# A change to a kernel

A Trainium2 kernel in Tile. Each change is traced through the code before it is run; then its result is given, and at the end why.

## The inputs

From the reference program:

~~~python
D_MODEL = 2048
BATCH = 1
SEQ = 256
DEPTH = 1
DEC_BATCH = 1
DEC_SEQ = 1024
PAST_LEN = 128
N_MEM = 256
D_MIX = D_MODEL
EPS = 1e-6
SSD_WIDTH = D_MIX // 2
SSD_HEAD_DIM = 64
SSD_HEADS = SSD_WIDTH // SSD_HEAD_DIM
SSD_GROUPS = 2
SSD_STATE = 128
SSD_CHUNK = 128
D_CONV = 5
CONV_CH = SSD_WIDTH + 2 * SSD_GROUPS * SSD_STATE
DT_MIN = 1e-3
DT_MAX = 1e-1
ATT_WIDTH = D_MIX // 4
ATT_HEAD_DIM = 64
ATT_HEADS = ATT_WIDTH // ATT_HEAD_DIM
ATT_KV_HEADS = 2
WINDOW = 128
BLOCK = 128
MEM_WIDTH = D_MIX - SSD_WIDTH - ATT_WIDTH
MEM_HEADS = 4
MEM_HEAD_DIM = MEM_WIDTH // MEM_HEADS
IN_SIZES = (CONV_CH, SSD_WIDTH, 2 * SSD_HEADS,
            ATT_HEADS * ATT_HEAD_DIM, ATT_KV_HEADS * ATT_HEAD_DIM, ATT_KV_HEADS * ATT_HEAD_DIM, ATT_WIDTH,
            MEM_WIDTH, MEM_WIDTH)
D_IN = sum(IN_SIZES)
kernel_name = 'hymba_bidir_ssd_swa_mem_encoder'
_drawn_inputs = setup_inputs
def setup_inputs(seed: int = 0) -> dict:
    key = jax.random.key(seed)
    ks = jax.random.split(key, 24)
    f32 = jnp.float32
    def nrm(k, shape, scale):
        return jax.random.normal(k, shape, f32) * scale
    u = jax.random.uniform(ks[8], (DEPTH, 2, SSD_HEADS), f32)
    dt0 = jnp.exp(u * (math.log(DT_MAX) - math.log(DT_MIN)) + math.log(DT_MIN))
    return {
        'x_prompt': nrm(ks[0], (BATCH, SEQ, D_MODEL), 1.0),
        'x_sample': nrm(ks[1], (DEC_BATCH, DEC_SEQ, D_MODEL), 1.0),
        'mem_prompt': nrm(ks[2], (BATCH, N_MEM, D_MODEL), 1.0),
        'mem_sample': nrm(ks[3], (DEC_BATCH, N_MEM, D_MODEL), 1.0),
        'norm_g': 1.0 + nrm(ks[4], (DEPTH, D_MODEL), 0.02),
        'w_in': nrm(ks[5], (DEPTH, D_MODEL, D_IN), D_MODEL ** -0.5),
        'conv_w': nrm(ks[6], (DEPTH, D_CONV, CONV_CH), D_CONV ** -0.5),
        'conv_b': nrm(ks[7], (DEPTH, CONV_CH), 0.02),
        'dt_bias': dt0 + jnp.log(-jnp.expm1(-dt0)),
        'a_log': jnp.log(jax.random.uniform(ks[9], (DEPTH, 2, SSD_HEADS), f32, minval=1.0, maxval=16.0)),
        'd_skip': 1.0 + nrm(ks[10], (DEPTH, SSD_HEADS), 0.02),
        'ssd_norm_g': 1.0 + nrm(ks[11], (DEPTH, SSD_WIDTH), 0.02),
        'q_norm_g': 1.0 + nrm(ks[12], (DEPTH, ATT_HEAD_DIM), 0.02),
        'k_norm_g': 1.0 + nrm(ks[13], (DEPTH, ATT_HEAD_DIM), 0.02),
        'sink': nrm(ks[14], (DEPTH, ATT_HEADS), 0.5),
        'mem_norm_g': 1.0 + nrm(ks[15], (DEPTH, D_MODEL), 0.02),
        'w_mem_kv': nrm(ks[16], (DEPTH, D_MODEL, 2 * MEM_WIDTH), D_MODEL ** -0.5),
        'mq_norm_g': 1.0 + nrm(ks[17], (DEPTH, MEM_HEAD_DIM), 0.02),
        'mk_norm_g': 1.0 + nrm(ks[18], (DEPTH, MEM_HEAD_DIM), 0.02),
        'w_out': nrm(ks[19], (DEPTH, D_MIX, D_MODEL), D_MIX ** -0.5),
    }
def setup_inputs(seed=0):
    import zlib
    import numpy as np
    out = dict(_drawn_inputs(seed))
    spreads = {}
    factors = {'norm_g': 3.399,
     'conv_b': 2.924,
     'd_skip': 8.0,
     'ssd_norm_g': 4.785,
     'q_norm_g': 8.0,
     'k_norm_g': 8.0,
     'sink': 8.0,
     'mem_norm_g': 8.0,
     'mq_norm_g': 8.0,
     'mk_norm_g': 8.0}
    for name, (base, spread) in spreads.items():
        noise = np.random.default_rng([zlib.crc32(name.encode()), seed]).standard_normal(out[name].shape)
        drawn = base * np.exp(spread * noise) if base else spread * noise
        out[name] = __import__('jax').numpy.asarray(drawn.astype(out[name].dtype))
    for name, factor in factors.items():
        out[name] = (out[name] * factor).astype(out[name].dtype)
    return out
~~~

## The kernel

This version passes the check below. Parts that the changes do not touch are left out, as marked.

~~~python
import math
from collections import deque
from contextlib import ExitStack
import concourse.bass as bass
import concourse.tile as tile
from concourse import mybir
from concourse.masks import make_identity
from concourse._compat import with_exitstack
F32 = mybir.dt.float32
F32R = mybir.dt.float32r
BF16 = mybir.dt.bfloat16
I32 = mybir.dt.int32
U32 = mybir.dt.uint32
AF = mybir.ActivationFunctionType
ALU = mybir.AluOpType
AX = mybir.AxisListType
P = 128
D = 2048
KT = D // P
NT = 10
NS = 8
EPS = 1e-6
HP = (30, 100, 100)
MR = ((1.75, 0), (1.75, 0))
SCR = 1024
CH, WB, RB, WA, WBB = 4, 3, 4, 5, 4
RBB = 3
RATES = ({'kv': (2.0, 1.0), 'z1': (3.0, 1.6)},
         {'kv': (1.4, 1.5), 'x': (2.1, 2.15), 'q': (2.2, 2.5), 'za': (2.05, 2.5), 'z0': (2.0, 2.6),
          'z1': (1.9, 2.65), 'mq': (1.9, 2.8), 'zm': (1.9, 2.85), 'o': (1.95, 1.9)})
FAR = 1e30
UNITS = (0, 8, 1, 9, 2, 10, 3, 11, 4, 12, 5, 13, 6, 7)
PAIRS = ('za0', 'za1', 'zm0', 'zm1', 'y0', 'y1', 'm0', 'm1', 'x0', 'x1', 'x2', 'x3', 'x4', 'x5')
C_X, C_Z, C_DT, C_Q, C_K, C_V, C_ZA, C_MQ, C_ZM = 0, 1536, 2560, 2592, 3104, 3232, 3360, 3872, 4384
R_G, R_MG, R_SG, R_CB, R_CW, R_N = 0, 16, 32, 40, 52, 112
# ... lines 36 to 42 left out
):
    nc = tc.nc
    V, A, G, T, S = nc.vector, nc.scalar, nc.gpsimd, nc.tensor, nc.sync
    x_prompt, x_sample, mem_prompt, mem_sample = x_prompt[0], x_sample[0], mem_prompt[0], mem_sample[0]
    def xrow(t):
        return x_sample[t * P:(t + 1) * P] if t < NS else x_prompt[(t - NS) * P:(t - NS + 1) * P]
    def mrow(i):
        return mem_sample[i * P:(i + 1) * P] if i < 2 else mem_prompt[(i - 2) * P:(i - 1) * P]
    cp = ctx.enter_context(tc.tile_pool(name="cp", bufs=1))
    xp = ctx.enter_context(tc.tile_pool(name="xp", bufs=1))
    wp = ctx.enter_context(tc.tile_pool(name="wp", bufs=3))
    rp = ctx.enter_context(tc.tile_pool(name="rp", bufs=2))
    ev = ctx.enter_context(tc.tile_pool(name="ev", bufs=2))
    sm = ctx.enter_context(tc.tile_pool(name="sm", bufs=2))
    early, beside = ExitStack(), ExitStack()
    fin = early.enter_context(tc.tile_pool(name="early", bufs=1))
    acc = ctx.enter_context(tc.tile_pool(name="acc", bufs=5, space=bass.MemoryType.PSUM))
    mix = ctx.enter_context(tc.tile_pool(name="mix", bufs=3, space=bass.MemoryType.PSUM))
    dr = ctx.enter_context(tc.tile_pool(name="dr", bufs=1, space=bass.MemoryType.DRAM))
    def const(shape, name, dtype=F32):
        return cp.tile(shape, dtype, tag=name, name=name)
    def lconst(shape, name, dtype=F32):
        return cl.tile(shape, dtype, tag=name, name=name)
    def psum(name):
        return mix.tile([P, 512], F32, tag="mix", name=name)
# ... lines 68 to 74 left out
    whole = rp.tile([P, 640], F32, tag="ch", name="whole", bufs=CH)[:, :P]
# ... lines 76 to 80 left out
    def dram(shape, name):
        return dr.tile(shape, F32, tag=name, name=name)
# ... lines 83 to 97 left out
    def rsqrt(dst, src, scale, n):
        G.tensor_scalar(out=dst, in0=src, scalar1=scale, scalar2=EPS, op0=ALU.mult, op1=ALU.add)
        G.tensor_tensor(out=dst, in0=dst, in1=mhalf[:, :n], op=ALU.pow)
    def hv(ap, n=8):
        return ap.rearrange("p (h d) -> p h d", h=n)
    def hb(ap, n, d):
        return ap.unsqueeze(2).broadcast_to([P, n, d])
# ... lines 105 to 107 left out
    def queue(lane, fn, ts):
        for t in ts:
            lanes[lane].append(((fn.__name__, t), fn(t)))
    marks = []
    def step(lane):
        name, gen = lane[0]
        try:
            with ExitStack() as st:
                for ins in marks:
                    st.enter_context(tc.issue_after(ins))
                next(gen)
        except StopIteration:
            lane.popleft()
            done.add(name)
    owed = [0.0, 0.0]
    def pump(rates):
        for i in range(2):
            owed[i] = owed[i] + rates[i] if lanes[i] else 0.0
        while max(owed) >= 1:
            i = turn[0] ^ 1
            i = turn[0] = i if owed[i] >= 1 else i ^ 1
            owed[i] -= 1
            if lanes[i]:
                step(lanes[i])
    def need(fn, ts):
        for t in ts:
            while (fn.__name__, t) not in done:
                step(next(x for x in lanes if any(nm == (fn.__name__, t) for nm, _ in x)))
# ... lines 136 to 138 left out
    def new_quad(q):
        cur["H", q] = xp.tile([P, 4, 640], F32R, tag=f"xH{q}", name=f"xH{q}")
        cur["L", q] = xp.tile([P, 4, 640], F32R, tag=f"xL{q}", name=f"xL{q}")
    def fill_direct(q, j, src, gain=None, n=640, norm=False):
        ch = rp.tile([P, 640], F32, tag="ch", name="chd", bufs=CH)[:, :n]
# ... lines 144 to 158 left out
    def wsplit(raw, h, l):
        a = A.activation(h, raw, AF.Copy)
        b = V.tensor_sub(l, raw, h.bitcast(F32))
        marks[:] = a.ins, b.ins
    def w_laid(src, n):
        def load(k, raw):
            S.dma_start(raw, src[k])
        return load, n
    def laid_in(name):
        o, n, tok_ = W_AT[name]
        flat = w_in_laid[o:o + D * n]
        return flat.rearrange("(k p c) -> k p c", p=P, c=n if tok_ else 512)
    def w_in_rows(name):
        return w_laid(laid_in(name), W_AT[name][1])
    def w_mem_rows(c):
        return w_laid(w_mem_laid[c], 512)
    def w_out_rows(c):
        return w_laid(w_out_laid[c], 512)
    TURNED = [4 * q + m for q in (0, 2, 1, 3) for m in range(4)]
    PAIRED = [k + 8 * i for k in range(8) for i in range(2)]
    def block_tok(w, nt, evac, before_last=None, feats=range(KT), places=range(KT)):
        load, n = w
        ps = [acc.tile([P, 512], F32, tag="acc", name="acc") for _ in range(nt)]
        hls = {}
        for k in range(KT):
            raw = wp.tile([P, 512], F32, tag="wraw", name="wraw", bufs=RB)
            load(feats[k], raw[:, :n])
            with tc.high_priority(offset=HP[2]):
                h = wp.tile([P, 512], F32R, tag="wh", name="wh", bufs=WB)
                l = wp.tile([P, 512], F32R, tag="wl", name="wl", bufs=WB)
                wsplit(raw[:, :n], h[:, :n], l[:, :n])
            hls[k] = h, l
            if k == KT - 2:
                continue
            if k == KT - 1 and before_last is not None:
                before_last(k)
            for t in range(nt):
# ... lines 196 to 209 left out
    def block_feat(name, evac):
        ps = [[acc.tile([P, 512], F32, tag="acc", name="acc") for _ in range(2)] for _ in range(2)]
        src = laid_in(name)
        hls = {}
        for kk in range(KT // 2):
            raw = wp.tile([P, 512], F32, tag="wraw", name="wraw", bufs=RB)
            S.dma_start(raw, src[kk])
            with tc.high_priority(offset=HP[2]):
                h = wp.tile([P, 2, 256], F32R, tag="wh", name="wh", bufs=WB)
                l = wp.tile([P, 2, 256], F32R, tag="wl", name="wl", bufs=WB)
# ... lines 220 to 224 left out
            for kks in ([(kk - 1, kk)] if tail else [(kk,)]):
                for f in range(2):
                    for k in [2 * x + j for x in kks for j in range(2)]:
                        q, m = divmod(k, 4)
                        sh, sl = [x[:, k % 2, f * P:(f + 1) * P] for x in hls[k // 2]]
                        for half in range(2):
# ... lines 231 to 234 left out
                            T.matmul(o, sl, cur["H", q][:, m, c], start=False, stop=(k == KT - 1))
                    if tail and f == 0:
                        with tc.high_priority(offset=HP[1]):
                            evac(0, ps[0])
# ... lines 239 to 242 left out
    def ev_gate(c, base):
        def f(i, ps):
            z = ev.tile([P, 512], F32, tag="evt" if i % 2 else "evu", name="zs")
            A.activation(z, ps, AF.Tanh, scale=0.5)
            V.scalar_tensor_tensor(out=z, in0=z, scalar=1.0, in1=ps, op0=ALU.add, op1=ALU.mult)
            S.dma_start(z_d[c][base + i], z)
        return f
    def ev_gateT(c, grp, f0):
        def f(fc, ps):
            z = ev.tile([P, 640], F32, tag="evu", name="zs")
            for b in range(2):
                zb, p = z[:, b * 320:b * 320 + 320], ps[b][:, :320]
                A.activation(zb, p, AF.Tanh, scale=0.5)
                V.scalar_tensor_tensor(out=zb, in0=zb, scalar=1.0, in1=p, op0=ALU.add, op1=ALU.mult)
            S.dma_start(zT_d[c][grp][:, f0 + fc, :], z)
        return f
    def ev_raw(dst, base):
        def f(i, ps):
            z = ev.tile([P, 512], F32, tag="evt" if i % 2 else "evu", name="qs")
            A.activation(z, ps, AF.Copy)
            S.dma_start(dst[base + i], z)
        return f
    def ev_dtkv(base):
        def f(i, ps):
            t = base + i
            r = ev.tile([P, P], F32, tag="evt" if i % 2 else "evu", name="kraw")
            A.activation(r, ps[:, 32:160], AF.Copy)
            S.dma_start(k_d[t], r)
            V.tensor_add(dt_all[:, t, :], ps[:, :32], dtb)
            V.tensor_copy(v_all[:, i + (2 if base else 0), :], ps[:, 160:288])
        return f
    left = deque()
    def some_left():
        with ExitStack() as st:
            for ins in marks:
                st.enter_context(tc.issue_after(ins))
            left.popleft()()
    def conv_work(grp, fc, u):
# ... lines 281 to 283 left out
        def first_tap():
            c.append(ev.tile([P, 650], F32, tag="evt", name="c")[:, :n])
            A.activation(c[0], u[:, :n], AF.Identity, scale=cw[0], bias=vec[:, R_CB + fc:R_CB + fc + 1])
        def tap(k):
            if grp == 0 and k == 2:
                V.tensor_copy(carry[:, fc, :], u[:, 638:642])
            V.scalar_tensor_tensor(out=c[0], in0=u[:, k:k + n], scalar=cw[k], in1=c[0], op0=ALU.mult, op1=ALU.add)
        def silu():
            A.activation(u[:, :n], c[0], AF.Tanh)
        def last():
            V.scalar_tensor_tensor(out=u[:, :n], in0=u[:, :n], scalar=1.0, in1=c[0], op0=ALU.add, op1=ALU.mult)
            if grp == 0:
                S.dma_start(xbc_d[fc, :, 0:638], u[:, :638])
            else:
                S.dma_start(xbc_d[fc, :, 638:1024], u[:, :386])
                S.dma_start(xbc_d[fc, :, 1024:1280], u[:, 390:646])
        return [first_tap] + [lambda k=k: tap(k) for k in range(1, 5)] + [silu, last]
    def conv_two(a, b):
        def both(f, g):
            def h():
                f()
                g()
            return h
        return a[:4] + [both(a[4], b[0]), both(a[5], b[1]), a[6]] + b[2:]
    def ev_conv(grp, f0):
        us = []
        def f(fc, ps):
            fc = f0 + fc
            u = ev.tile([P, 650], F32, tag="evu", name="u")
            V.tensor_copy(u[:, 0:4], carry[:, fc, :])
            V.memset(u[:, 388:392], 0.0)
            V.memset(u[:, 648:650], 0.0)
            A.activation(u[:, 4:324], ps[0][:, :320], AF.Copy)
            A.activation(u[:, 324:388], ps[1][:, :64], AF.Copy)
            A.activation(u[:, 392:648], ps[1][:, 64:320], AF.Copy)
            us.append(u)
            if len(us) == 2:
                left.extend(conv_two(*[conv_work(grp, f0 + i, us[i]) for i in range(2)]))
        return f
    def ev_out(c0):
        def f(t, ps):
            if t in (0, 3):
                yt = rp.tile([P, 640], F32, tag="ch", name="yt", bufs=CH)[:, :512]
            else:
                yt = ev.tile([P, 512], F32, tag="evt" if t == 2 else "evu", name="yt")
            S.dma_start(yt, xrow(t)[:, c0:c0 + 512])
            V.tensor_add(yt, ps, yt)
            S.dma_start(y_first[t * P:(t + 1) * P, c0:c0 + 512], yt)
        return f
    def w2(name):
        return mp.tile([P, 512], F32, tag="wa", name=name, bufs=WA)
    def ev_mk(i, ps):
        kr = ev.tile([P, 512], F32, tag="evt" if i % 2 else "evu", name="mkr")
        A.activation(kr, ps, AF.Copy)
        S.dma_start(mr_d[i], kr)
    def ev_mv(i, ps):
        o = ev.tile([P, 512], F32, tag="evt" if i % 2 else "evu", name="mvo")
        A.activation(o, ps, AF.Copy)
        S.dma_start(mv_d[:, i, :], o)
    def mk_prep(i):
# ... lines 344 to 347 left out
        ss = sm.tile([P, 4], F32, tag="s4", name="ss", bufs=4)
        sq = w2("sq")
        rm = rx[:, 10 + i:11 + i]
        A.activation(sq, kr, AF.Square, scale=rm)
        V.reduce_sum(out=ss, in_=hv(sq, 4), axis=AX.X)
        r = sm.tile([P, 4], F32, tag="s4", name="r", bufs=4)
# ... lines 354 to 372 left out
    def mem_values(b):
        S.dma_start(mv, mv_d[:, 2 * b:2 * b + 2, :])
        yield
        yield
        for a in range(2):
            V.tensor_scalar(out=mv[:, a, :], in0=mv[:, a, :], scalar1=rx[:, 10 + 2 * b + a:11 + 2 * b + a],
                            scalar2=None, op0=ALU.mult)
        yield
    def mem_swap(_):
        for b in range(2):
            k = w2("mki")
            S.dma_start(hv(k, 2), mk_d[:, 2 * b:2 * b + 2, :])
            hh = mkH[:, 2 * b:2 * b + 2, :]
            A.activation(hh, hv(k, 2), AF.Copy)
            V.tensor_sub(mkL[:, 2 * b:2 * b + 2, :], hv(k, 2), hh.bitcast(F32))
        yield
    def k_prep(t):
# ... lines 390 to 392 left out
        ss = sm.tile([P, 2], F32, tag="s2", name="kss", bufs=4)
# ... lines 394 to 396 left out
        rr = sm.tile([P, 2], F32, tag="s2", name="krr", bufs=4)
# ... lines 398 to 402 left out
        kh = mp.tile([P, 4, 2, 64], F32R, tag="wa", name="kh", bufs=WA)
# ... lines 404 to 418 left out
    def kv_shift():
        V.tensor_copy(kT[:, :, 0:2 * P], kT[:, :, 3 * P:5 * P].bitcast(F32))
        V.tensor_copy(kL[:, :, 0:2 * P], kL[:, :, 3 * P:5 * P].bitcast(F32))
        V.tensor_copy(v_all[:, 0:2, :], v_all[:, 3:5, :])
    def dt_prep(t0):
# ... lines 424 to 426 left out
        t6 = (t0 + 1) % 6
        wj, dd = [a[:, t6:t6 + 5, :].rearrange("p t h -> p (t h)") for a in (wj_all, dd_all)]
        t5 = lambda a: a.rearrange("p (t h) -> p t h", t=5)
        x = flat(dt_all)
        e, s = [mp.tile([P, 512], F32, tag="xs", name=n, bufs=2)[:, :160] for n in "es"]
        w, l = [mp.tile([P, 512], F32, tag="ya", name=n, bufs=2)[:, :160] for n in "wl"]
        V.scalar_tensor_tensor(out=e, in0=x, scalar=-1.0, in1=x, op0=ALU.mult, op1=ALU.min)
        A.activation(e, e, AF.Exp)
        V.tensor_scalar(out=s, in0=e, scalar1=2.0, scalar2=None, op0=ALU.add)
        V.reciprocal(out=s, in_=s)
# ... lines 437 to 461 left out
        T.matmul(ps[:, 160:320], ones, da, start=True, stop=True)
        ac = wb("ac", shape=(P, 512))
        A.activation(ac[:, :320], ps[:, :320], AF.Copy)
        for _ in range(2):
            A.activation(s, l, AF.Exp)
            d = da
            V.tensor_sub(d, w, s)
# ... lines 469 to 471 left out
            V.scalar_tensor_tensor(out=l, in0=d, scalar=2.0, in1=l, op0=ALU.mult, op1=ALU.add)
        A.activation(flat(eacs_all), ac[:, 0:160], AF.Exp)
        A.activation(flat(cd_all), ac[:, 160:320], AF.Exp)
        V.tensor_sub(wj, l, ac[:, 0:160])
        V.tensor_add(dd, wj, ac[:, 160:320])
        A.activation(dd, dd, AF.Exp)
        yield
        ps = psum("pact")
        T.transpose(ps[:, :P], ac[:, 0:128], ident)
        T.transpose(ps[:32, P:2 * P], ac[:, 128:160], ident)
        acT = wb("acT", shape=(P, 512))
        A.activation(acT[:, :P], ps[:, :P], AF.Copy)
        A.activation(acT[:32, P:2 * P], ps[:32, P:2 * P], AF.Copy)
# ... lines 485 to 487 left out
    def attn(t):
# ... lines 489 to 501 left out
        ss = sm.tile([P, 8], F32, tag="s8", name="qss", bufs=4)
        V.reduce_sum(out=ss, in_=hv(sq), axis=AX.X)
        r = sm.tile([P, 8], F32, tag="s8", name="qr", bufs=4)
# ... lines 505 to 512 left out
        for b in range(2):
            qh = mp.tile([P, 4, 2, 64], F32R, tag="wa", name="qh", bufs=WA)
# ... lines 515 to 522 left out
            o = mp.tile([P, 512], F32R, tag="qT", name="qT", bufs=2)
# ... lines 524 to 530 left out
        def scores(rr):
            lg = mp.tile([P, 2, 385], F32, tag="lg", name="lg", bufs=2)
            G.tensor_copy(lg[:, :, nk:nk + 1], ns8[:, rr, :].unsqueeze(2))
            nm = sm.tile([P, 2], F32, tag="m2", name="nm", bufs=10)
# ... lines 535 to 542 left out
            den = sm.tile([P, 2], F32, tag="m2", name="den", bufs=10)
            for kv in range(2):
                A.activation(lg[:, kv, :nk + 1], lg[:, kv, :nk + 1], AF.Exp, scale=-1.0, bias=nm[:, kv:kv + 1],
                             accum_out=den[:, kv:kv + 1])
            V.reciprocal(out=den, in_=den)
# ... lines 548 to 551 left out
        def turn_(rr):
            lg = state_.pop(rr)
            if rr % 2 == 0:
                state_["pT"] = mp.tile([P, 2, 2, 384], F32, tag="pT", name="pT", bufs=1)
            pT = state_["pT"]
            for kv in range(2):
                pt = psum("ppt")
                for a in range(na):
                    T.transpose(pt[:, a * P:(a + 1) * P], lg[:, kv, a * P:(a + 1) * P], ident)
                A.activation(pT[:, kv, rr % 2, :nk], pt[:, :nk], AF.Copy)
        oT = w2("oT")
        def values(half):
            pT = state_.pop("pT")
            po = psum("po")
            for a in range(na):
                for kv in range(2):
                    T.matmul(hv(po[kv * 64:kv * 64 + 64, :2 * P], 2), v_all[:, s0 + a, kv * 64:kv * 64 + 64],
                             pT[:, kv, :, a * P:(a + 1) * P], start=(a == 0), stop=(a == na - 1))
            c = slice(half * 2 * P, (half + 1) * 2 * P)
            V.tensor_mul(oT[:, c], po[:, :2 * P], z[:, c])
# ... lines 572 to 594 left out
    def mem_attn(t):
        grp, ti = divmod(t, 5)
        tc_ = slice(ti * P, (ti + 1) * P)
        qr = mp.tile([P, 512], F32R, tag="wa", name="mq", bufs=WA)
# ... lines 599 to 604 left out
        def turned():
            ps = psum("pmq")
            for h in range(4):
                T.transpose(ps[:, h * P:(h + 1) * P].bitcast(F32R), qr[:, h * P:(h + 1) * P], identr)
            return ps
# ... lines 610 to 612 left out
        ss = sm.tile([P, 4], F32, tag="s4", name="mss", bufs=4)
        V.reduce_sum(out=ss, in_=hv(sq, 4), axis=AX.X)
        r = sm.tile([P, 4], F32, tag="s4", name="mr", bufs=4)
# ... lines 616 to 618 left out
        qh = mp.tile([P, 512], F32R, tag="qT", name="mqh", bufs=2)
        A.activation(qh, feat_, AF.Copy)
        ql = mp.tile([P, 512], F32R, tag="qT", name="mql", bufs=2)
# ... lines 622 to 627 left out
        def scores(hp):
# ... lines 629 to 636 left out
            m = sm.tile([P, 2], F32, tag="m2", name="mm", bufs=10)
            V.reduce_max(out=m, in_=hv(ps, 2), axis=AX.X)
            V.scalar_tensor_tensor(out=m, in0=m, scalar=-1.0, in1=r[:, 2 * hp:2 * hp + 2], op0=ALU.mult, op1=ALU.mult)
            pr = mp.tile([P, 512], F32, tag="lg", name="mpr", bufs=2)
            den = sm.tile([P, 2], F32, tag="m2", name="mden", bufs=10)
            for j in range(2):
                A.activation(pr[:, j * 256:(j + 1) * 256], ps[:, j * 256:(j + 1) * 256], AF.Exp,
                             scale=r[:, 2 * hp + j:2 * hp + j + 1], bias=m[:, j:j + 1], accum_out=den[:, j:j + 1])
            V.reciprocal(out=den, in_=den)
            for j in range(2):
# ... lines 647 to 650 left out
        def turn_(hp):
            pr = st_[hp]
            pt = psum("pmt")
            for a in range(4):
                T.transpose(pt[:, a * P:(a + 1) * P], pr[:, a * P:(a + 1) * P], ident)
            if hp == 0:
                st_["pT"] = mp.tile([P, 2, 768], F32, tag="pT", name="mpT", bufs=1)
            pT = st_["pT"][:, hp, :512]
            A.activation(pT, pt, AF.Copy)
            st_[hp] = pT
        oT = w2("moT")
        def values(hp):
            pT = st_.pop(hp)
            po = psum("pmo")
            for j in range(2):
                h = 2 * hp + j
                for a in range(2):
                    T.matmul(po[:, j * P:(j + 1) * P], mv[:, a, h * P:(h + 1) * P],
                             pT[:, (2 * j + a) * P:(2 * j + a + 1) * P], start=(a == 0), stop=(a == 1))
            c = slice(hp * 256, (hp + 1) * 256)
            V.tensor_mul(oT[:, c], po[:, :256], z[:, c])
# ... lines 672 to 685 left out
    def wb(name, dtype=F32, shape=(P, 512)):
        return mp.tile(list(shape), dtype, tag="wb", name=name, bufs=WBB)
    def ssd_up(t):
# ... lines 689 to 691 left out
        bcr = mp.tile([P, 4, P], F32R, tag="bc", name="bc", bufs=1)
# ... lines 693 to 695 left out
        for g in range(2):
            x = wb("xc", F32R, shape=(P, 4, P))
            S.dma_start(x.bitcast(F32), xbc_d[4 * g:4 * g + 4, :, tok].rearrange("f p c -> p f c"))
            xc.append(x)
# ... lines 700 to 705 left out
        bth = mp.tile([P, 2, P], F32R, tag="btok", name="bth", bufs=1)
        btl = mp.tile([P, 2, P], F32R, tag="btl", name="btl", bufs=1)
        V.tensor_copy(bth, hv(ps[:, 256:512], 2))
        V.tensor_sub(btl, hv(ps[:, 256:512], 2), bth.bitcast(F32))
        cb = mp.tile([P, 2, P], F32, tag="cb", name="cb", bufs=1)
        A.activation(cb, hv(ps[:, :256], 2), AF.Copy)
        yield
        cd2 = wb("cd2", shape=(P, 2, P))
        V.tensor_mul(cd2, cb, ident.unsqueeze(1).broadcast_to([P, 2, P]))
        cbd = sm.tile([P, 2], F32, tag="s2", name="cbd", bufs=4)
        V.reduce_sum(out=cbd, in_=cd2, axis=AX.X)
        dco = sm.tile([P, 16], F32, tag="dco", name="dco", bufs=2)
# ... lines 718 to 721 left out
        mts = {}
        rows_ = {}
        def rows(q):
            rf = mp.tile([P, 512], F32, tag="rf", name="rf", bufs=2)
            mt = mp.tile([P, 512], F32, tag="rb", name="rb", bufs=RBB)
            r0 = 32 * (t % 5) + 4 * q
            for d, r in enumerate((rf, mt)):
                S.dma_start(r, ac_d[t // 5][r0 + 16 * d:r0 + 16 * d + 4, :]
                            .rearrange("h c -> (h c)").partition_broadcast(P))
            rows_[q] = rf, mt
        xsT = []
        for g in range(2):
# ... lines 734 to 736 left out
            xt = mp.tile([P, 512], F32, tag="xs", name="xs", bufs=2)
# ... lines 738 to 740 left out
        def into(ps, g, h, l):
            T.matmul(ps, bth[:, g, :], h, start=True, stop=False)
            T.matmul(ps, bth[:, g, :], l, start=False, stop=False)
            T.matmul(ps, btl[:, g, :], h, start=False, stop=True)
        ya = []
        for g in range(2):
            c = slice(g * 512, (g + 1) * 512)
            a = mp.tile([P, 512], F32, tag="ya", name="ya", bufs=2)
            ya.append(a)
            rows(g)
            if not last:
                xf = wb("xf")
                V.tensor_mul(hv(xf), hv(xsT[g]), hb(dd_all[:, (t + 1) % 6, 8 * g:8 * g + 8], 8, 64))
                fh = wb("fh", F32R)
                A.activation(fh, xf, AF.Copy)
            if not first:
                pf = psum("pyf")
                T.matmul(pf, bc[:, 2 + g, :], state[:, c], start=True, stop=True)
                V.tensor_mul(hv(a), hv(pf), hb(eacs_all[:, t, 8 * g:8 * g + 8], 8, 64))
            yield
            if not last:
                fl = wb("fl", F32R)
                V.tensor_sub(fl, xf, fh.bitcast(F32))
            if not first:
                xb = wb("xb")
                V.tensor_mul(hv(xb), hv(xsT[g]), hb(dd_all[:, (t + 1) % 6, 16 + 8 * g:24 + 8 * g], 8, 64))
                bh = wb("bh", F32R)
                A.activation(bh, xb, AF.Copy)
            yield
            if not last:
                ps = psum("pst")
                into(ps, g, fh, fl)
                if t == 0 and g == 0:
                    need(mk_prep, range(4))
                if first:
                    V.tensor_copy(state[:, c], ps)
                else:
                    V.tensor_mul(hv(state[:, c]), hv(state[:, c]), hb(cd_all[:, t, 8 * g:8 * g + 8], 8, 64))
                    V.tensor_add(state[:, c], state[:, c], ps)
                yield
            if not first:
                bl = wb("bl", F32R)
                V.tensor_sub(bl, xb, bh.bitcast(F32))
                yield
                ps = psum("pst")
                into(ps, g, bh, bl)
                st = wb("st")
                A.activation(st, ps, AF.Copy)
                S.dma_start(sb_d[t][:, c], st)
                yield
        def expo(q):
            for d, r in enumerate(rows_[q]):
                for j in range(4):
                    c = slice(j * P, (j + 1) * P)
                    h = 16 * d + 4 * q + j
                    A.activation(r[:, c], r[:, c], AF.Identity, bias=wj_all[:, (t + 1) % 6, h:h + 1])
        def choose(q):
            rf, mt = rows_[q]
            V.copy_predicated(hv(mt, 4), upper.bitcast(U32).unsqueeze(1).broadcast_to([P, 4, P]), hv(rf, 4))
            A.activation(mt, mt, AF.Exp)
        def weights(q):
            mt = rows_.pop(q)[1]
            V.tensor_mul(hv(mt, 4), hv(mt, 4), cb[:, q // 2, :].unsqueeze(1).broadcast_to([P, 4, P]))
            mts[q] = mt
        def diag(g):
            py = psum("py")
            for h in range(8):
                mt = mts[2 * g + h // 4]
                T.matmul(py[:, h * 64:h * 64 + 64], mt[:, (h % 4) * P:(h % 4 + 1) * P],
                         xsT[g][:, h * 64:h * 64 + 64], start=True, stop=True)
            sk = wb("sk") if not first else ya[g]
            V.tensor_mul(hv(sk), hv(xsT[g]), hb(dco[:, 8 * g:8 * g + 8], 8, 64))
            if not first:
                V.tensor_add(ya[g], ya[g], sk)
            V.tensor_add(ya[g], ya[g], py)
            S.dma_start(yp_d[t][:, g * 512:(g + 1) * 512], ya[g])
        expo(0)
        yield
        yield
        yield
        choose(0)
        expo(1)
        rows(2)
        yield
        yield
        yield
        weights(0)
        choose(1)
        yield
        expo(2)
        yield
        weights(1)
        yield
        diag(0)
        choose(2)
        rows(3)
        yield
        yield
        yield
        weights(2)
        yield
        expo(3)
        yield
        yield
        choose(3)
        yield
        weights(3)
        yield
        yield
        diag(1)
        yield
    last_y = {}
    def norm_ssd():
        if "y" in last_y:
            t, ys, rs = last_y.pop("y")
            for g in range(2):
                V.tensor_scalar(out=ys[g], in0=ys[g], scalar1=rs[:, g:g + 1], scalar2=None, op0=ALU.mult)
                last_y[g] = t, ys[g]
    def turn_ssd(g):
        if g in last_y:
            t, y = last_y.pop(g)
            ps = psum("pr")
            for j in range(4):
                T.transpose(ps[:, j * P:(j + 1) * P], y[:, j * P:(j + 1) * P], ident)
            o = mp.tile([P, 512], F32, tag="rb", name="so", bufs=RBB)
            A.activation(o, ps, AF.Copy)
            S.dma_start(oT_d[2 + g][t // 5][:, :, t % 5 * P:(t % 5 + 1) * P], hv(o, 4))
    def ssd_down(t):
        first = t in (0, NS)
        last = t in (NS - 1, NT - 1)
        tok = slice(t * P, (t + 1) * P)
        ss = sm.tile([P, 2], F32, tag="s2", name="yss", bufs=4)
        if not last:
            cc = mp.tile([P, 2, P], F32, tag="btok", name="cc", bufs=1)
            S.dma_start(cc, xbc_d[10:12, :, tok].rearrange("f p c -> p f c"))
        ld = []
        for g in range(2):
            c = slice(g * 512, (g + 1) * 512)
            y = mp.tile([P, 512], F32, tag="ya" if t % 2 else "rf", name="yd", bufs=2)
            S.dma_start(y, yp_d[t][:, c])
            if g == 0 and t < 5:
                z = mp.tile([P, 512], F32R, tag="xs", name="zd", bufs=2)
                S.dma_start(hv(z.bitcast(F32), 4), yT_d[:, :, tok])
            else:
                z = mp.tile([P, 512], F32, tag="xs", name="zd", bufs=2)
                S.dma_start(z, z_d[g][t])
            st = None
            if not first:
                st = state[:, c] if last else wb("st2")
                S.dma_start(st, sb_d[t][:, c])
            ld.append((y, z, st))
        yield
        yield
        yield
        norm_ssd()
        yield
        for g in range(2):
            c = slice(g * 512, (g + 1) * 512)
            y, z, st = ld[g]
            if g == 0 and t < 5:
                zr, z = z, psum("pz")
                for j in range(4):
                    T.transpose(z[:, j * P:(j + 1) * P].bitcast(F32R), zr[:, j * P:(j + 1) * P], identr)
            if not last:
                pf = psum("pyb")
                T.matmul(pf, cc[:, g, :], state[:, c], start=True, stop=True)
                y2 = wb("y3")
                V.tensor_mul(hv(y2), hv(pf), hb(eacs_all[:, t, 16 + 8 * g:24 + 8 * g], 8, 64))
                V.tensor_add(y, y, y2)
            V.tensor_mul(y, y, z)
            A.activation(z, y, AF.Square, scale=0.5, accum_out=ss[:, g:g + 1])
            if not first and not last:
                V.tensor_mul(hv(state[:, c]), hv(state[:, c]), hb(cd_all[:, t, 16 + 8 * g:24 + 8 * g], 8, 64))
                V.tensor_add(state[:, c], state[:, c], st)
            yield
            turn_ssd(g)
            if g == 0:
                yield
        rs = sm.tile([P, 2], F32, tag="s2", name="yrs", bufs=4)
        rsqrt(rs, ss, 1.0 / 512, 2)
        G.tensor_scalar(out=rs, in0=rs, scalar1=0.5, scalar2=None, op0=ALU.mult)
        last_y["y"] = t, [x[0] for x in ld], rs
        yield
        if first:
            for _ in range(3):
                yield
            norm_ssd()
            yield
            yield
            for g in range(2):
                turn_ssd(g)
                yield
    seven = {1: (0, 0, 0), 2: (0, 1, 5), 6: (1, 1, 2), 5: (1, 0, 1), 3: (1, 2, 6), 7: (0, 3, 3), 4: (0, 2, 4)}
    raw, sums, rows = {}, {}, {}
    def seven_load(k):
        q, j = divmod(k, 4)
        raw[k] = [rp.tile([P, 640], F32, tag="ch", name=n, bufs=CH) for n in ("ra", "rb_")]
        S.dma_start(raw[k][0], oT_d[q][1][:, j, :])
        S.dma_start(raw[k][1], oT_d[2 + q][1][:, j, :])
    def seven_sums(k):
        a, b = raw[k]
        A.activation(b, b, AF.Copy, scale=vec[:, R_SG + k:R_SG + k + 1])
        a, b = hv(a, 2), hv(b, 2)
        t, u = sums[k] = [fin.tile([P, 2, 320], F32, tag="tt", name="tt", bufs=4) for _ in range(2)]
        for o, x, y in ((t[:, 0], a[:, 1], a[:, 0]), (u[:, 0], b[:, 1], a[:, 1]), (t[:, 1], b[:, 1], t[:, 0]),
                        (u[:, 1], b[:, 0], t[:, 1])):
            V.tensor_sub(o, x, y)
    def in_two(k, c, src):
        h, l = [x[:, c] for x in rows[k]]
        A.activation(h, src, AF.Copy)
        V.tensor_sub(l, src, h.bitcast(F32))
    def seven_rows(k):
        if k < 4:
            rows[k] = [fin.tile([P, 7, 320], F32R, tag=f"{n}{k}", name=n, bufs=1) for n in ("rH", "rL")]
        else:
            rows[k] = [xp.tile([P, 8, 320], F32R, tag=f"x{n}{k - 4}", name=f"r{n}") for n in "HL"]
        a, b = raw.pop(k)
        in_two(k, slice(0, 1), hv(a, 2)[:, 0:1])
        in_two(k, slice(5, 7), hv(b, 2))
    def seven_split(k, i):
        in_two(k, slice(1 + 2 * i, 3 + 2 * i), sums[k][i])
# ... lines 962 to 968 left out
    def beside_step(j):
        with ExitStack() as st:
            for ins in marks:
                st.enter_context(tc.issue_after(ins))
            for f, *args in sorted(plan.get(j, ()), key=lambda x: (x[0] is seven_load, x[1])):
                f(*args)
    def ev_pair(u):
        r0, r1 = [ev.tile([P, 2, 320], F32, tag=n, name="yr") for n in ("evt", "evu")]
        w = rp.tile([P, 2, 320], F32, tag="ch", name="yu", bufs=CH)
        rows_ = [slice(c, c + P) for c in (u * P, D // 2 + u * P)]
        for r, c in zip((r0, r1), rows_):
            S.dma_start(r, hv(x_turned[1, c, :], 2))
        def add(out, ps, x):
            V.tensor_tensor(out=out, in0=ps, in1=x, op=ALU.add)
        def f(p, ps):
# ... lines 984 to 994 left out
            elif p == 3:
                add(r0[:, 1], ps, r0[:, 1])
                S.dma_start(hv(y_turned[rows_[0], :], 2), r0)
            elif p == 7:
                add(r1, ps.unsqueeze(1).broadcast_to([P, 2, 320]), r1)
                S.dma_start(y_turned[rows_[1], 320:], r1[:, 1])
            else:
                add(r1[:, 0], ps, r1[:, 0])
                S.dma_start(y_turned[rows_[1], :320], r1[:, 0])
        return f
    ahead = []
    def weight_sums(src, i):
        if i >= 8 * src.shape[0]:
            return
        if i == 0 and src is w_in_pairs:
            raw = fin.tile([P, 512], F32, tag="xst", name="wraw0")
        elif i == 1 and src is w_in_pairs:
            raw = ev.tile([P, 512], F32, tag="evt", name="wraw1")
        else:
            raw = wp.tile([P, 512], F32, tag="wraw", name="wraw", bufs=RB)
        S.dma_start(raw, src[i // 8, i % 8])
        with tc.high_priority(offset=HP[2]):
            sums = fin.tile([P, 384], F32, tag="ws", name="ws", bufs=3)
# ... lines 1018 to 1023 left out
    def block_pair(src, u, rows_of, begin, lead=1):
        ps = {p: (acc.tile([P, 512], F32, tag="acc", name="acc") if i < 5 else psum("accm"))[:, :320]
              for i, p in enumerate(seven)}
        parts = {}
        for k in range(8):
            weight_sums(src, 8 * u + k + lead)
            with tc.high_priority(offset=HP[2]):
                raw, sums = ahead.pop(0)
                h = [wp.tile([P, 512], F32R, tag="wh", name="wh", bufs=WB),
                     fin.tile([P, 384], F32R, tag="sh", name="sh", bufs=3)]
                l = [wp.tile([P, 512], F32R, tag="wl", name="wl", bufs=WB),
                     fin.tile([P, 384], F32R, tag="sl", name="sl", bufs=3)]
# ... lines 1036 to 1054 left out
    def rows_out(k, p, c):
        return [x[:, c] for x in rows[k]]
    tt = {}
    def rows_in(k, p, c):
        if c in (1, 2, 3, 4):
            return [x[:, {1: 0, 3: 1, 4: 2, 2: 3}[c]] for x in tt[k]]
        q, m = divmod(k if p == 1 else k + 8, 4)
        return [cur[n, q][:, m, 320 * (p == 3):320 * (p == 3) + 320] for n in "HL"]
    def p_load(k):
        raw[k] = [rp.tile([P, 640], F32, tag="ch", name=n, bufs=CH) for n in ("ra", "rb_")]
        for i in range(2):
            r = k + 8 * i
            S.dma_start(raw[k][i], x_turned[0, r * P:(r + 1) * P, :])
    def p_fill(k):
        for i, x in enumerate(raw[k]):
            q, j = divmod(k + 8 * i, 4)
            if j == 0:
                new_quad(q)
            g_ = R_G + k + 8 * i
            V.scalar_tensor_tensor(out=x, in0=x, scalar=vec[:, g_:g_ + 1], in1=rbc, op0=ALU.mult, op1=ALU.mult)
            h, l = cur["H", q][:, j, :], cur["L", q][:, j, :]
            A.activation(h, x, AF.Copy)
            V.tensor_sub(l, x, h.bitcast(F32))
    def p_sums(k):
        a, b = [hv(x, 2) for x in raw[k]]
        for o, x, y in ((a[:, 0], a[:, 1], a[:, 0]), (a[:, 1], b[:, 1], a[:, 1]), (b[:, 1], b[:, 1], a[:, 0]),
                        (b[:, 0], b[:, 0], b[:, 1])):
            V.tensor_sub(o, x, y)
    def p_split(k):
        tt[k] = h, l = [fin.tile([P, 4, 320], F32R, tag=f"{n}{k}", name=n) for n in ("tH", "tL")]
        for i, x in enumerate(raw.pop(k)):
            c = slice(2 * i, 2 * i + 2)
            A.activation(h[:, c], hv(x, 2), AF.Copy)
            V.tensor_sub(l[:, c], hv(x, 2), h[:, c].bitcast(F32))
# ... lines 1089 to 1094 left out
    def p_step(j):
        if j == 9:
            need(x_rows, [0])
        with ExitStack() as st:
            for ins in marks:
                st.enter_context(tc.issue_after(ins))
            if j in (25, 27):
                weight_sums(w_in_pairs, (j - 25) // 2)
            for f, k in sorted(p_plan.get(j, ()), key=lambda x: ((p_split, p_sums, p_fill, p_load).index(x[0]), x[1])):
                f(k)
    def ev_seven(kind, f0):
        work, o = (conv_left, 2) if kind is None else (turned_left if kind is mT_d else gate_left, 0)
        def begin(u):
            if kind is None:
                tiles = [rp.tile([P, 650], F32, tag="ch", name="u", bufs=CH) for _ in range(2)]
                for x in tiles:
                    V.memset(x[:, :2], 0.0)
            else:
                tiles = [ev.tile([P, 650], F32, tag="evu", name="r") for _ in range(2)]
            r0, r1 = [hv(x[:, o:o + 640], 2) for x in tiles]
            w = None
            def f(p, ps):
                nonlocal w
                if p == 1:
                    w = fin.tile([P, 2, 320], F32, tag="xst", name="yu")
# ... lines 1120 to 1135 left out
    def conv_left(_, f0, us):
        return conv_two(*[conv_work(0, f0 + i, us[i]) for i in range(2)])
    def turned_left(dst, f0, rs):
        def store():
            for i in range(2):
                S.dma_start(dst[:, f0 + i, :], rs[i][:, :640])
        return [store]
    def gate_left(dst, f0, rs):
        th = []
        def tanhs():
            for r in rs:
                th.append(ev.tile([P, 640], F32, tag="evt", name="th"))
                A.activation(th[-1], r[:, :640], AF.Tanh, scale=0.5)
        def last(i):
            V.scalar_tensor_tensor(out=th[i], in0=th[i], scalar=1.0, in1=rs[i][:, :640], op0=ALU.add, op1=ALU.mult)
            S.dma_start(dst[:, f0 + i, :], th[i])
        return [tanhs, lambda: last(0), lambda: last(1)]
    def stats(tiles, place, ahead=4, group=None):
# ... lines 1154 to 1156 left out
        for g in range(0, n, group):
            m = min(group, n - g)
            for i in range(m + ahead):
                if i >= ahead:
                    t, c = divmod(g + i - ahead, 4)
                    if c == 0:
                        s4 = sm.tile([P, 4], F32, tag="s4", name="xs4", bufs=4)
                    x = pieces.pop(g + i - ahead)
                    A.activation(x, x, AF.Square, accum_out=s4[:, c:c + 1])
                    if c == 3:
# ... lines 1167 to 1175 left out
    def x_stats(_):
        yield from stats([(xrow(t), t) for t in range(5)],
                         lambda i: ev.tile([P, 512], F32, tag="evt" if i % 2 else "evu", name="xst"))
    def stage_stats():
        yield from stats([(mrow(i), 10 + i) for i in range(4)] + [(xrow(t), t) for t in range(5, 10)],
                         lambda i: fin.tile([P, 512], F32, tag="xst", name="sst"), ahead=1, group=3)
    def run(gen, rates, after=None, hold=0, lag=2, extra=None):
        for k in gen:
            if after is not None and k % 4 == 3:
                pend.extend(after(k // 4))
            if hold:
# ... lines 1187 to 1191 left out
            else:
                if loaded and (len(loaded) == lag or not pend or k >= KT - 4):
                    next(loaded.popleft())
                if pend and k < KT - 4:
                    loaded.append(pend.popleft()())
                    next(loaded[-1])
# ... lines 1198 to 1201 left out
    def part(fn, *a, **kw):
        return lambda: fn(*a, **kw)
    def x_rows(grp):
        yield
        yield
        for o, n in ((0, 4), (4, 1)):
            ps = psum("prx")
            for i in range(n):
                t = 5 * grp + o + i
                T.matmul(ps[:, i * P:(i + 1) * P], rx[:, t:t + 1].broadcast_to([P, P]), ident, start=True, stop=True)
            V.tensor_copy(rbc[:, o * P:(o + n) * P], ps[:, :n * P])
        yield
    def refill_x(grp):
        def f(q):
            need(x_rows, [grp])
            return [part(fill_direct, q, j, x_turned[grp, (4 * q + j) * P:(4 * q + j + 1) * P, :],
                         gain=vec[:, R_G + 4 * q + j:R_G + 4 * q + j + 1], norm=True) for j in range(4)]
        return f
    def refill_o(grp):
        def f(q):
            need((attn, mem_attn, ssd_down, ssd_down)[q], range(grp * 5, grp * 5 + 5))
            return [part(fill_direct, q, j, oT_d[q][grp][:, j, :],
                         gain=None if q < 2 else vec[:, R_SG + 4 * (q - 2) + j:R_SG + 4 * (q - 2) + j + 1])
                    for j in range(4)]
        return f
    def refill_mem(q):
        return [part(fill_direct, (0, 2, 1, 3)[q], j, mem_turned[(4 * q + j) * P:(4 * q + j + 1) * P, :],
                     gain=vec[:, R_MG + 4 * q + j:R_MG + 4 * q + j + 1], n=512) for j in range(4)]
    def distances(_):
        disti = mp.tile([P, 512], I32, tag="wa", name="disti", bufs=WA)[:, :384]
# ... lines 1232 to 1245 left out
    def vectors(_):
# ... lines 1247 to 1258 left out
        for h in range(8):
            G.memset(steep[:, h:h + 1], -2.0 ** (h + 1))
        A.activation(aneg, aneg, AF.Exp)
        V.tensor_scalar(out=aneg, in0=aneg, scalar1=-1.0, scalar2=None, op0=ALU.mult)
        yield
    vec = const([P, R_N], "vec")
    A.dma_start(vec, vecs)
    warm = sm.tile([P, 1], F32, tag="warm", name="warm", bufs=1)
    A.activation(warm, one, AF.Exp)
    zero = ev.tile([P, 256], F32, tag="evt", name="zero")
    V.memset(zero, 0.0)
# ... lines 1270 to 1281 left out
    def tok(name, w, evac, after=None, grp=0):
        run(block_tok(w, 5, evac), RATES[grp][name], after)
    def feat(name, b, evac, grp, after=None, extra=None):
        run(block_feat(f"{name}{b}", evac), [r / 2 for r in RATES[grp][name]], after, lag=3, extra=extra)
# ... lines 1286 to 1303 left out
    cl = beside.enter_context(tc.tile_pool(name="cl", bufs=1))
    mp = beside.enter_context(tc.tile_pool(name="mp", bufs=2))
# ... lines 1306 to 1313 left out
    cd_all = lconst([P, NT, 32], "cd_all")
    wj_all = lconst([P, 6, 32], "wj_all")
    dd_all = lconst([P, 6, 32], "dd_all")
    state = lconst([P, 1024], "state")
# ... lines 1318 to 1335 left out
    def when_done(n, then):
        told = []
        def f(k):
            for _ in range(n):
                if left:
                    some_left()
            if not left and not told:
                told.append(then())
        return f
# ... lines 1345 to 1347 left out
    def one_left(k):
        if left:
            some_left()
    for b in range(6):
        feat("x", b, ev_conv(1, 2 * b), 1, extra=one_left)
    def gate(name, c, after=None):
        for b in range(2):
            feat(name, b, ev_gateT(c, 1, 2 * b), 1, after if b else None)
# ... lines 1356 to 1377 left out
    for c in range(2, 4):
        j0 = 16 * (c - 3)
        for k in block_tok(w_out_rows(c), 5, ev_out(c * 512), before_last=lambda _: beside_step(j0 + 14)):
            if j0 + k == -7:
# ... lines 1382 to 1385 left out
                fin = ctx.enter_context(tc.tile_pool(name="fin", bufs=2))
# ... lines 1387 to 1391 left out
    for u in range(8):
        for k in block_pair(w_out_pairs, u, rows_out, ev_pair):
            if u == 0 and k < 3:
                beside_step(16 + k)
def _blocks():
    import numpy as np
    r = np.arange
    out = [("kv", np.r_[C_DT:C_DT + 32, C_K:C_K + 256], True)]
    out += [(n, r(c, c + 512), True) for n, c in (("q", C_Q), ("mq", C_MQ), ("z0", C_Z), ("z1", C_Z + 512))]
    out += [(f"x{b}", r(C_X + 256 * b, C_X + 256 * b + 256), False) for b in range(6)]
    za = r(C_ZA, C_ZA + 512).reshape(2, 4, 64).transpose(1, 0, 2).reshape(512)
    out += [(f"za{b}", za[256 * b:256 * b + 256], False) for b in range(2)]
    out += [(f"zm{b}", r(C_ZM + 256 * b, C_ZM + 256 * b + 256), False) for b in range(2)]
    return out
# ... lines 1406 to 1409 left out
_INS = ['x_prompt', 'x_sample', 'mem_prompt', 'mem_sample', 'dt_bias', 'a_log', 'd_skip', 'q_norm_g', 'k_norm_g',
        'sink', 'mq_norm_g', 'mk_norm_g', 'x_turned', 'mem_turned', 'w_in_laid', 'w_in_pairs', 'w_mem_laid', 'w_out_laid',
        'w_out_pairs', 'vecs']
_OUTS = [((640, 2048), 'float32'), ((2048, 640), 'float32')]
def kernel(**inputs):
# ... lines 1415 to 1419 left out
    rows = _np.concatenate([_np.asarray(inputs['x_sample'])[0], _np.asarray(inputs['x_prompt'])[0]])
# ... lines 1421 to 1440 left out
    for name in _INS:
        a = _np.ascontiguousarray(inputs[name])
        arrays[f"in_{name}_dram"] = a
        args.append(nc.dram_tensor(f"in_{name}_dram", a.shape, _mybir.dt.from_np(a.dtype), kind="ExternalInput").ap())
    for i, (shape, dtype) in enumerate(_OUTS):
        dt = _mybir.dt.from_np(_np.dtype(dtype))
        args.append(nc.dram_tensor(f"out_{i}_dram", shape, dt, kind="ExternalOutput").ap())
# ... lines 1448 to 1453 left out
~~~

## The check

Each version is built for the chip and then run in the instruction-level simulator with its race detector on. The run must end, and the outputs must be finite and agree with the reference within bounds. A version can fail by a data race, a semaphore race, a deadlock, NaN or inf, wrong values, a read of memory that it has not written, or a refusal by the build. The simulator fills memory that was never written with NaN and refuses most reads of bytes that still belong to an earlier tile. Tile gives a tile its slot at its first write; tiles of one tag take their slots in the order in which the code first writes them, while other ready work may be reordered; a deadlock over slots is found when the kernel is built. The race detector takes semaphore waits and drains, with what follows from them, as order. Queue order serves between TensorE's matmuls and transposes, except in the row-tile case below; on another engine it does not order a compute instruction's write after an earlier compute instruction's read, whatever the distance. It also counts as data races, when nothing orders them, two engines on one PSUM bank and 32-partition quadrant, reads included; two matmuls from different row tiles of one tiling mode into one bank and quadrant; and two Pool instructions in which different Q7 cores both read or both write the same 16 partitions, the cores being counted from each operand's start partition. A wait on an engine's compute instruction covers its earlier compute instructions. Most reads of SBUF or PSUM bytes last written under another tensor's name are refused, padding included.

## Change 1, to the kernel above

~~~diff
--- before.py
+++ after.py
@@ -793,13 +793,10 @@
                 for j in range(4):
                     c = slice(j * P, (j + 1) * P)
                     h = 16 * d + 4 * q + j
-                    A.activation(r[:, c], r[:, c], AF.Identity, bias=wj_all[:, (t + 1) % 6, h:h + 1])
+                    A.activation(r[:, c], r[:, c], AF.Exp, bias=wj_all[:, (t + 1) % 6, h:h + 1])
         def choose(q):
-            rf, mt = rows_[q]
+            rf, mt = rows_.pop(q)
             V.copy_predicated(hv(mt, 4), upper.bitcast(U32).unsqueeze(1).broadcast_to([P, 4, P]), hv(rf, 4))
-            A.activation(mt, mt, AF.Exp)
-        def weights(q):
-            mt = rows_.pop(q)[1]
             V.tensor_mul(hv(mt, 4), hv(mt, 4), cb[:, q // 2, :].unsqueeze(1).broadcast_to([P, 4, P]))
             mts[q] = mt
         def diag(g):
@@ -824,27 +821,21 @@
         yield
         yield
         yield
-        weights(0)
         choose(1)
-        yield
         expo(2)
         yield
-        weights(1)
         yield
         diag(0)
+        rows(3)
+        yield
         choose(2)
-        rows(3)
-        yield
-        yield
-        yield
-        weights(2)
+        yield
         yield
         expo(3)
         yield
         yield
+        yield
         choose(3)
-        yield
-        weights(3)
         yield
         yield
         diag(1)
@@ -908,6 +899,8 @@
                 V.tensor_mul(hv(y2), hv(pf), hb(eacs_all[:, t, 16 + 8 * g:24 + 8 * g], 8, 64))
                 V.tensor_add(y, y, y2)
             V.tensor_mul(y, y, z)
+            if g == 0 and t < 5:
+                z = wb("zq")
             A.activation(z, y, AF.Square, scale=0.5, accum_out=ss[:, g:g + 1])
             if not first and not last:
                 V.tensor_mul(hv(state[:, c]), hv(state[:, c]), hb(cd_all[:, t, 16 + 8 * g:24 + 8 * g], 8, 64))
~~~

### Trace

1. Hunks in diff order.
 - `expo`: the function on `r[:, c]` becomes `AF.Exp`, still with `bias=wj_all[:, (t + 1) % 6, h:h + 1]`. It touches tags "rf" (bufs=2) and "rb" (RBB=3).
 - `choose`: it pops `rows_`, loses its own Exp on `mt`, and takes over the `cb` multiply and `mts[q] = mt`. `weights` is gone.
 - Schedule: the four `weights` calls are dropped; `rows(3)` now stands before `choose(2)`; yields move.
 - `ssd_down`: for `g == 0 and t < 5`, the Square's main output goes to a new `wb("zq")`, tag "wb" (WBB=4), instead of PSUM tile "pz".

2. Dictionary order. `expo(q)` reads `rows_[q]` and `choose(q)` now pops it. The sequence is rows(0) and rows(1) in the g loop, then expo(0), choose(0), expo(1), rows(2), choose(1), expo(2), diag(0), rows(3), choose(2), expo(3), choose(3), diag(1). Each expo(q) follows rows(q) and precedes choose(q). diag(0) reads mts[0] and mts[1], set by choose(0) and choose(1). diag(1) reads mts[2] and mts[3], set by choose(2) and choose(3). No key is missing.

3. Slots of "rf", two. rf0 and rf1 are written by rows(0) and rows(1). rows(2) needs rf0, whose last reader is `V.copy_predicated` in choose(0), written earlier. rows(3) needs rf1, last read in choose(1), also earlier. `yd` in ssd_down with even t takes the same tag, and by then choose(2) and choose(3) have been issued. The tag closes.

4. Slots of "rb", three. mt0, mt1 and mt2 fill them. rows(3) writes the fourth and waits for the release of mt0, whose last reader is the matmul in `diag(0)`. The new code issues `diag(0)` and then `rows(3)`, so the release does not depend on anything after the wait. choose(2) on mt2 needs no new slot. No cycle appears.

5. Slots of "wb" with "zq". Take t = 3: `st2` for g=0 and g=1 hold two slots, `y3` takes a third, `zq` a fourth. `y3` is released by `V.tensor_add(y, y, y2)`, and `zq` after the Square, since nothing reads `zq`. g=0's `st2` is released by the state add. For g=1 the next `y3` needs a slot that earlier instructions free. At t = 0 `first` holds, so no `st2` exists, only `y3` and `zq`. The tile is [128, 512] F32, as the tag already holds, so space does not grow. No deadlock.

6. Operands of the Square. `y` is F32 in SBUF, `zq` is F32 in SBUF, and `accum_out=ss[:, g:g + 1]` is unchanged. ScalarE may write SBUF. "pz" is last read by `V.tensor_mul(y, y, z)`, before the Python name is rebound, so the PSUM tile is released earlier than before. The values in `ss` stay the same.

7. Ordering of the chain Exp, copy_predicated, multiply, matmul. `A.activation` writes `r` in place, V reads `rf` and updates `mt`, V multiplies `mt` by `cb`, T reads it. All are accesses to pool tiles that Tile tracks, so its semaphores order ACT to V and V to PE. Dropping ACT's middle Exp drops the V to ACT to V handoff; the two V instructions on `mt` are a tracked same-engine dependency as well. `hv(mt, 4)` and the broadcast `cb` keep their shapes. No race is visible.

8. Arithmetic equality for chosen elements. Before: select(row + wj), then exp, then times cb. After: exp of both, select, then times cb. For each selected element the result is identical. The question left is the unselected elements: what does Exp produce there?

9. Exponents. Each 128-column slice of r holds one head's cumulated `ac` along the free dimension, from `ac_d`, the same on every partition, and the bias is wj = l − ac, from `V.tensor_sub(wj, l, ac[:, 0:160])`, with l the logarithm that the lines `A.activation(s, l, AF.Exp)` and `V.tensor_sub(d, w, s)` refine. So element (p, c) has exponent ac[c] + l[p] − ac[p]. `e, s, w` prepare dt by a softplus, and `aneg` is −exp(a_log), negative, so forward ac falls with position. For c ≥ p, which the copy takes through `upper`, ac[c] − ac[p] ≤ 0. For c < p, the other triangle, it is positive: the sum of dt·|A| over the tokens between. The backward tile has the mirrored problem in the triangle that the copy overwrites. Part of dt_prep is left out, but selecting one tile in one triangle shows this form.

10. Magnitude. |A| is drawn from 1 to 16. The raw dt is x normalised times `norm_g` (factor 3.399) through `w_in` of scale D^-0.5, so its spread is near 3.4. `dt_bias` is the inverse softplus of 1e-3..1e-1, about −6.9 to −2.25. With a bias near −4.6 the mean of softplus is roughly 3.4·(0.160 − 1.35·0.089) ≈ 0.14, rising to perhaps 0.2 with the soft tail. For |A| = 8, 127 tokens give 127·0.14·8 ≈ 142. A head with |A| near 15 and a higher bias gives several hundred. l[p] takes off only a few units, up to about 10 for small dt.

11. fp32 Exp overflows above about 88.7. So corners of the unselected triangle, such as p = 127 and c = 0, reach exp(130) or more in several of the 16 heads, which is +inf. The Trainium skill on ScalarE's activation states that exp has a high saturation range and no clamp to a finite selected triangle; it gives +Inf→+Inf for the special input. No printed line clamps r between `S.dma_start(r, ac_d...)` and the Exp: no min is applied.

12. Does the inf reach the output? In `mt`, the positions under `upper` are overwritten from `rf` where rf's exponent is at most l[p], so finite; the other positions of `mt` are its own valid triangle. copy_predicated is a select, not a multiply, so inf times 0 does not arise. After choose, `mt` is finite. The infinities therefore live only in `rf` and in `mt` between Exp and select, as written results of an ACTIVATE. Under the check, inf on the way counts as a failure along with inf in an output. The former order, select first and Exp after, never produced one.

13. Weighing. Slots, keys, shapes, ordering and "zq" close in steps 2 to 7. Final values would match if the intermediate infinities were ignored. The first concern met is Exp in `expo(0)` on an early tile, with an exponent well above 88 in the discarded triangle, on every schedule. The remaining doubt is whether a discarded inf in an intermediate tile is caught. The forecast is inf on the way.

Verdict before the run: it produces NaN or inf (chance of passing: 18 in 100).

### Result

The version produced NaN or inf.

~~~text
NonfiniteError: dt.float32@rf_7008_set:[[512, 128], [1, 128]]_acted has 652 nonfinite elements, 3.9794921875%
~~~

## Trying a fix

Steps 11 and 12 found it: 652 of the 512 × 128 elements of `rf`, written in `expo` with `AF.Exp`, are nonfinite, from discarded positive exponents. With Exp kept ahead of the select, the repair can bound the biased sum before Exp in both `rf` and `mt`; bounding the row at one constant before the bias would not suffice.

~~~diff
--- before.py
+++ after.py
@@ -794,5 +794,7 @@
                     c = slice(j * P, (j + 1) * P)
                     h = 16 * d + 4 * q + j
-                    A.activation(r[:, c], r[:, c], AF.Exp, bias=wj_all[:, (t + 1) % 6, h:h + 1])
+                    V.tensor_scalar(out=r[:, c], in0=r[:, c], scalar1=wj_all[:, (t + 1) % 6, h:h + 1],
+                                    scalar2=80.0, op0=ALU.add, op1=ALU.min)
+                A.activation(r, r, AF.Exp)
         def choose(q):
             rf, mt = rows_.pop(q)
~~~

Every argument of Exp is now at most 80, so each result stays below about 6e34, inside fp32. Selected exponents are at most the small log of dt, so the bound leaves them alone. No tile or slot is added, and Tile orders the in-place handoff from V to ACT. The doubt left is a race or slot fault of the change that appears later than this message. Chance of passing: 87 in 100.

The patched version passed the check.

The run confirms that bounding the biased sum closes the overflow in the simulator; the patched version was not run on a chip. The same bound stands on `rf` and on `mt`. By the printed code it changes only elements that the select discards, so what it gains is that no inf is written, which this check demands. It gives up the bias folded into Exp: each `expo(q)` gains eight V instructions and a V to ACT handoff. "652 of the 512 × 128 elements" is false: the pattern names 128 partitions of 128 columns, 16384 elements, and 512 is the row step.

## Why change 1 failed

The rule comes from the message: a nonfinite value that an ACTIVATE writes to an intermediate tile fails the run even if a later select discards it. Before the change `expo` only added the bias with `AF.Identity`, `copy_predicated` took the valid triangle, and Exp ran on `mt` afterwards, so it never saw the large exponents.

The printed code copies from `rf` only under `upper` and overwrites `mt` there, so on a chip the infinities would likely be discarded and only this check would object. The lines that set `upper` are left out; that it covers c ≥ p is inferred. Not run on a chip.

The trace in hindsight. Steps 9 and 12 decided it, with the overflow limit of step 11. Step 10 recounts correctly: 1.35·0.089 = 0.120, 3.4·0.040 ≈ 0.14, 127·0.14·8 ≈ 142. Its head values rest on estimates, with part of dt_prep left out. Its "up to about 10" for l[p] is too low: with its own spread of 3.4 and bias of −4.6, a raw dt two spreads below zero gives l ≈ −11.4, and three give about −14.8. The exponents of several hundred still pass 88.7.

Step 11 is false in crediting the skill with "no clamp to a finite selected triangle": the Trainium skill's page "ScalarE: Activation LUTs" lists "clamp out-of-range inputs to ±max" as range handling and gives +Inf→+Inf as a special input. The message settles that nonfinite values were written.

The first result settles step 13's doubt whether a discarded inf is caught. The patched version keeps `zq`, the merged `choose` and the new schedule, and its pass bears out in the simulator that keys, slots and operands hold. It does not test step 7's chain as written, since V now stands before the Exp, and step 3's order of `yd` after `choose(3)` rests on lane code that is left out.

To carry over. When an exponential is moved ahead of a select, check the exponents of the discarded elements too; where they can pass about 88.7 in fp32, bound them or keep the select first. Under this check an inf that an ACTIVATE writes to an intermediate tile fails even if the select throws it away.
